# Earlier GpSimd staging for the next trip in the attention and delta-rule phases

A Trainium2 kernel in raw Bass, reviewed for correctness before it was run.

## The reference

~~~python
import math
import jax, jax.numpy as jnp
from jax import lax
import numpy as np
D_MODEL = 1024
BATCH = 1
SEQ = 512
DEPTH = 1
ATTN_HEADS = 16
ATTN_KV_HEADS = 4
ATTN_HEAD_DIM = 64
ATTN_Q_WIDTH = ATTN_HEADS * ATTN_HEAD_DIM
ATTN_KV_WIDTH = ATTN_KV_HEADS * ATTN_HEAD_DIM
WINDOW = 128
ATTN_BLOCK = 128
DN_HEADS = 8
DN_KEY_DIM = 128
DN_VAL_DIM = 128
DN_QK_WIDTH = DN_HEADS * DN_KEY_DIM
DN_V_WIDTH = DN_HEADS * DN_VAL_DIM
DN_CONV = 4
DN_CONV_CH = 2 * DN_QK_WIDTH + DN_V_WIDTH
DN_CHUNK = 64
PEER_HEADS = 8
PEER_N_KEYS = 128
PEER_N_EXPERTS = PEER_N_KEYS * PEER_N_KEYS
PEER_HALF = 128
PEER_QUERY_DIM = 2 * PEER_HALF
PEER_TOPK = 16
PEER_TOKEN_BLOCK = 128
IN_SIZES = (ATTN_Q_WIDTH, ATTN_KV_WIDTH, ATTN_KV_WIDTH,
            DN_QK_WIDTH, DN_QK_WIDTH, DN_V_WIDTH, DN_V_WIDTH, DN_HEADS, DN_HEADS,
            D_MODEL, D_MODEL)
IN_COLS = sum(IN_SIZES)
EPS = 1e-6
NEG = -1e30
kernel_name = 'hybrid_swa_gdn_peer_block'
def rms_norm(x, gain):
    xf = x.astype(jnp.float32)
    y = xf * lax.rsqrt(jnp.mean(xf * xf, axis=-1, keepdims=True) + EPS)
    return (y * gain.astype(jnp.float32)).astype(x.dtype)
def l2_norm(x):
    xf = x.astype(jnp.float32)
    return xf * lax.rsqrt(jnp.sum(xf * xf, axis=-1, keepdims=True) + EPS)
def split_points():
    pts, acc = [], 0
    for s in IN_SIZES[:-1]:
        acc += s
        pts.append(acc)
    return pts
def causal_depthwise_conv(x, w):
    k_len, ch = w.shape
    return lax.conv_general_dilated(
        x, w[:, None, :].astype(x.dtype), window_strides=(1,), padding=[(k_len - 1, 0)],
        dimension_numbers=('NWC', 'WIO', 'NWC'), feature_group_count=ch)
def sliding_window_attention(q, k, v, sinks):
    b, s = q.shape[:2]
    nb = s // ATTN_BLOCK
    grp = ATTN_HEADS // ATTN_KV_HEADS
    qb = q.reshape(b, nb, ATTN_BLOCK, ATTN_KV_HEADS, grp, ATTN_HEAD_DIM)
    def with_prev(t):
        t = t.reshape(b, nb, ATTN_BLOCK, ATTN_KV_HEADS, ATTN_HEAD_DIM)
        prev = jnp.pad(t[:, :-1], ((0, 0), (1, 0), (0, 0), (0, 0), (0, 0)))
        return jnp.concatenate([prev, t], axis=2)
    kk, vv = with_prev(k), with_prev(v)
    scores = jnp.einsum('bnqhgd,bnkhd->bnhgqk', qb, kk).astype(jnp.float32) * (ATTN_HEAD_DIM ** -0.5)
    qi = jnp.arange(ATTN_BLOCK)[:, None]
    kj = jnp.arange(2 * ATTN_BLOCK)[None, :]
    rel = qi + ATTN_BLOCK - kj
    band = (rel >= 0) & (rel < WINDOW)
    blk = jnp.arange(nb)[:, None, None]
    mask = band[None] & ((blk > 0) | (kj >= ATTN_BLOCK)[None])
    scores = jnp.where(mask[None, :, None, None], scores, NEG)
    sink = jnp.broadcast_to(sinks.astype(jnp.float32).reshape(1, 1, ATTN_KV_HEADS, grp, 1, 1),
                            scores.shape[:-1] + (1,))
    probs = jax.nn.softmax(jnp.concatenate([scores, sink], axis=-1), axis=-1)[..., :-1]
    out = jnp.einsum('bnhgqk,bnkhd->bnqhgd', probs.astype(v.dtype), vv)
    return out.reshape(b, s, ATTN_Q_WIDTH)
def gated_delta_rule(q, k, v, g, beta):
    b, s, h, dk = q.shape
    dv = v.shape[-1]
    nc, cl = s // DN_CHUNK, DN_CHUNK
    def chunks(t):
        return t.astype(jnp.float32).reshape(b, nc, cl, h, t.shape[-1]).transpose(0, 3, 1, 2, 4)
    qc = chunks(q) * (dk ** -0.5)
    kc, vc = chunks(k), chunks(v)
    betac = beta.astype(jnp.float32).reshape(b, nc, cl, h).transpose(0, 3, 1, 2)
    gc = jnp.cumsum(g.astype(jnp.float32).reshape(b, nc, cl, h).transpose(0, 3, 1, 2), axis=-1)
    k_beta = kc * betac[..., None]
    v_beta = vc * betac[..., None]
    tril = jnp.tril(jnp.ones((cl, cl), dtype=bool))
    strict = jnp.tril(jnp.ones((cl, cl), dtype=bool), -1)
    diff = gc[..., :, None] - gc[..., None, :]
    decay = jnp.where(tril, jnp.exp(jnp.where(tril, diff, 0.0)), 0.0)
    a_low = jnp.where(strict, jnp.einsum('bhncd,bhnsd->bhncs', k_beta, kc) * decay, 0.0)
    eye = jnp.eye(cl, dtype=jnp.float32)
    t_mat = lax.linalg.triangular_solve(eye + a_low, jnp.broadcast_to(eye, a_low.shape),
                                        left_side=True, lower=True)
    u = jnp.einsum('bhncs,bhnse->bhnce', t_mat, v_beta)
    w = jnp.einsum('bhncs,bhnsd->bhncd', t_mat, k_beta * jnp.exp(gc)[..., None])
    qk = jnp.einsum('bhncd,bhnsd->bhncs', qc, kc) * decay
    def step(state, inp):
        q_i, k_i, u_i, w_i, g_i, qk_i = inp
        v_new = u_i - jnp.einsum('bhcd,bhde->bhce', w_i, state)
        o = (jnp.einsum('bhcd,bhde->bhce', q_i * jnp.exp(g_i)[..., None], state)
             + jnp.einsum('bhcs,bhse->bhce', qk_i, v_new))
        g_last = g_i[..., -1]
        state = (state * jnp.exp(g_last)[..., None, None]
                 + jnp.einsum('bhcd,bhce->bhde', k_i * jnp.exp(g_last[..., None] - g_i)[..., None], v_new))
        return state, o
    xs = tuple(jnp.moveaxis(t, 2, 0) for t in (qc, kc, u, w, gc, qk))
    state0 = jnp.zeros((b, h, dk, dv), jnp.float32)
    _, o = lax.scan(step, state0, xs)
    return o.transpose(1, 0, 3, 2, 4).reshape(b, s, h, dv)
def peer(xn, w_q, sub_keys, u_tab, v_tab):
    b, s, d = xn.shape
    q = (xn @ w_q).reshape(b, s, PEER_HEADS, 2, PEER_HALF)
    scores = jnp.einsum('bshpd,hpkd->bshpk', q, sub_keys).astype(jnp.float32)
    top_s, top_i = lax.top_k(scores, PEER_TOPK)
    cand_s = (top_s[..., 0, :, None] + top_s[..., 1, None, :]).reshape(b, s, PEER_HEADS, PEER_TOPK * PEER_TOPK)
    cand_i = (top_i[..., 0, :, None] * PEER_N_KEYS + top_i[..., 1, None, :]).reshape(b, s, PEER_HEADS, PEER_TOPK * PEER_TOPK)
    best_s, best_pos = lax.top_k(cand_s, PEER_TOPK)
    idx = jnp.take_along_axis(cand_i, best_pos, axis=-1)
    gate = jax.nn.softmax(best_s, axis=-1)
    n_tok = b * s
    nblk = n_tok // PEER_TOKEN_BLOCK
    sel = PEER_HEADS * PEER_TOPK
    xt = xn.reshape(nblk, PEER_TOKEN_BLOCK, d)
    it = idx.reshape(nblk, PEER_TOKEN_BLOCK, sel)
    gt = gate.reshape(nblk, PEER_TOKEN_BLOCK, sel).astype(xn.dtype)
    def block(args):
        xb, ib, gb = args
        ub = jnp.take(u_tab, ib, axis=0)
        vb = jnp.take(v_tab, ib, axis=0)
        hid = jax.nn.gelu(jnp.einsum('td,ted->te', xb, ub), approximate=False)
        return jnp.einsum('te,ted->td', hid * gb, vb)
    return lax.map(block, (xt, it, gt)).reshape(b, s, d)
def setup_inputs(seed: int = 0) -> dict:
    key = jax.random.key(seed)
    ks = jax.random.split(key, 22)
    L, D = DEPTH, D_MODEL
    def nrm(k, shape, scale):
        return jax.random.normal(k, shape, jnp.float32) * scale
    dt = jnp.exp(jax.random.uniform(ks[11], (L, DN_HEADS), jnp.float32,
                                    minval=math.log(1e-3), maxval=math.log(1e-1)))
    return {
        'x': nrm(ks[0], (BATCH, SEQ, D), 1.0),
        'c': nrm(ks[1], (BATCH, D), 1.0),
        'w_ada': nrm(ks[2], (L, D, 6 * D), 0.5 * D ** -0.5),
        'b_ada': nrm(ks[3], (L, 6 * D), 0.02),
        'norm1_gain': 1.0 + nrm(ks[4], (L, D), 0.02),
        'w_in': nrm(ks[5], (L, D, IN_COLS), D ** -0.5),
        'attn_q_norm': 1.0 + nrm(ks[6], (L, ATTN_HEAD_DIM), 0.02),
        'attn_k_norm': 1.0 + nrm(ks[7], (L, ATTN_HEAD_DIM), 0.02),
        'attn_sinks': nrm(ks[8], (L, ATTN_HEADS), 1.0),
        'dn_conv_w': nrm(ks[9], (L, DN_CONV, DN_CONV_CH), DN_CONV ** -0.5),
        'dn_a_log': jnp.log(jax.random.uniform(ks[10], (L, DN_HEADS), jnp.float32, minval=1.0, maxval=16.0)),
        'dn_dt_bias': dt + jnp.log(-jnp.expm1(-dt)),
        'dn_out_norm': 1.0 + nrm(ks[12], (L, DN_VAL_DIM), 0.02),
        'w_attn_branch': nrm(ks[13], (L, ATTN_Q_WIDTH, D), ATTN_Q_WIDTH ** -0.5),
        'w_dn_branch': nrm(ks[14], (L, DN_V_WIDTH, D), DN_V_WIDTH ** -0.5),
        'w_out': nrm(ks[15], (L, D, D), D ** -0.5),
        'norm2_gain': 1.0 + nrm(ks[16], (L, D), 0.02),
        'peer_w_q': nrm(ks[17], (L, D, PEER_HEADS * PEER_QUERY_DIM), D ** -0.5),
        'peer_sub_keys': nrm(ks[18], (L, PEER_HEADS, 2, PEER_N_KEYS, PEER_HALF), PEER_HALF ** -0.5),
        'peer_u': nrm(ks[19], (L, PEER_N_EXPERTS, D), D ** -0.5),
        'peer_v': nrm(ks[20], (L, PEER_N_EXPERTS, D), PEER_HEADS ** -0.5),
    }
def reference(x, c, w_ada, b_ada, norm1_gain, w_in, attn_q_norm, attn_k_norm, attn_sinks,
              dn_conv_w, dn_a_log, dn_dt_bias, dn_out_norm, w_attn_branch, w_dn_branch, w_out,
              norm2_gain, peer_w_q, peer_sub_keys, peer_u, peer_v):
    b, s, _ = x.shape
    for l in range(DEPTH):
        mod = jax.nn.silu(c) @ w_ada[l] + b_ada[l]
        shift1, scale1, gate1, shift2, scale2, gate2 = [m[:, None, :] for m in jnp.split(mod, 6, axis=-1)]
        h = rms_norm(x, norm1_gain[l]) * (1.0 + scale1) + shift1
        proj = h @ w_in[l]
        aq, ak, av, dq, dk, dv, dz, dbeta, dalpha, gate_a, gate_b = jnp.split(proj, split_points(), axis=-1)
        qa = rms_norm(aq.reshape(b, s, ATTN_HEADS, ATTN_HEAD_DIM), attn_q_norm[l])
        ka = rms_norm(ak.reshape(b, s, ATTN_KV_HEADS, ATTN_HEAD_DIM), attn_k_norm[l])
        va = av.reshape(b, s, ATTN_KV_HEADS, ATTN_HEAD_DIM)
        y_a = sliding_window_attention(qa, ka, va, attn_sinks[l]) @ w_attn_branch[l]
        qkv = jax.nn.silu(causal_depthwise_conv(jnp.concatenate([dq, dk, dv], axis=-1), dn_conv_w[l]))
        cq, ck, cv = jnp.split(qkv, [DN_QK_WIDTH, 2 * DN_QK_WIDTH], axis=-1)
        qd = l2_norm(cq.reshape(b, s, DN_HEADS, DN_KEY_DIM))
        kd = l2_norm(ck.reshape(b, s, DN_HEADS, DN_KEY_DIM))
        vd = cv.reshape(b, s, DN_HEADS, DN_VAL_DIM)
        beta = jax.nn.sigmoid(dbeta.astype(jnp.float32))
        g = -jnp.exp(dn_a_log[l].astype(jnp.float32)) * jax.nn.softplus(
            dalpha.astype(jnp.float32) + dn_dt_bias[l].astype(jnp.float32))
        od = gated_delta_rule(qd, kd, vd, g, beta).astype(x.dtype)
        od = rms_norm(od, dn_out_norm[l]) * jax.nn.silu(dz.reshape(b, s, DN_HEADS, DN_VAL_DIM))
        y_b = od.reshape(b, s, DN_V_WIDTH) @ w_dn_branch[l]
        mix = (jax.nn.sigmoid(gate_a) * y_a + jax.nn.sigmoid(gate_b) * y_b) @ w_out[l]
        x = x + gate1 * mix
        h2 = rms_norm(x, norm2_gain[l]) * (1.0 + scale2) + shift2
        x = x + gate2 * peer(h2, peer_w_q[l], peer_sub_keys[l], peer_u[l], peer_v[l])
    return x
_drawn_inputs = setup_inputs
def setup_inputs(seed=0):
    import zlib
    import numpy as np
    out = dict(_drawn_inputs(seed))
    spreads = {}
    factors = {'b_ada': 3.849,
     'norm1_gain': 8.0,
     'attn_q_norm': 8.0,
     'attn_k_norm': 8.0,
     'attn_sinks': 64.0,
     'dn_a_log': 4.375,
     'dn_out_norm': 23.546,
     'norm2_gain': 48.871}
    for name, (base, spread) in spreads.items():
        noise = np.random.default_rng([zlib.crc32(name.encode()), seed]).standard_normal(out[name].shape)
        drawn = base * np.exp(spread * noise) if base else spread * noise
        out[name] = __import__('jax').numpy.asarray(drawn.astype(out[name].dtype))
    for name, factor in factors.items():
        out[name] = (out[name] * factor).astype(out[name].dtype)
    return out
~~~

## The kernel before

This version passed the check below.

Parts that the change does not touch are left out, as marked.

~~~python
from contextlib import ExitStack
import concourse.bass as bass
from concourse import mybir
F32 = mybir.dt.float32
F32R = mybir.dt.float32r
I32 = mybir.dt.int32
U32 = mybir.dt.uint32
ALU = mybir.AluOpType
ACT = mybir.ActivationFunctionType
AX = mybir.AxisListType.X
P = 128
KB = 1024
SEQ = 512
D = 1024
KC = D // P
NT = SEQ // P
QW, KVW = 1024, 256
NH, NKV, HD = 16, 4, 64
DNH, DNK = 8, 128
DNW = DNH * DNK
CHUNK = 64
NCH = SEQ // CHUNK
COL_K = QW
COL_V = QW + KVW
COL_DN = QW + 2 * KVW
COL_Z = COL_DN + 3 * DNW
COL_BA = COL_Z + DNW
COL_GA = COL_BA + 2 * DNH
COL_GB = COL_GA + D
PH, NKEY, TOPK = 8, 128, 16
EPS = 1e-6
NEG = -1e30
LOWEST = -3.4e38
V_CHUNKS = (4, 5, 7, 3, 0, 6, 1, 2)
V_TERMS = [(k, x, y) for k in V_CHUNKS for x, y in ((1, 1), (0, 1), (1, 0))] + [(k, 0, 0) for k in V_CHUNKS]
LOG2E = 1.4426950408889634
LN2 = (0.693359375, -2.12194440e-4)
SLAB = 256
SLAB_BLOCKS = SLAB // P
BASE = 16640
# ... lines 41 to 57 left out
class Memory:
    def __init__(self, nc, ctx):
        self.nc, self.ctx = nc, ctx
        self.bank = [ctx.enter_context(nc.psum_tensor(f"bank{i}", [P, 512], F32)) for i in range(8)]
# ... lines 62 to 73 left out
    def sem(self, name):
        s = self.nc.alloc_semaphore(name)
# ... lines 76 to 99 left out
def phase_condition(nc, m, a, st):
# ... lines 101 to 123 left out
    N_SMALL = 13
    wada_v = a["w_ada"].rearrange("o (k p) n -> p (o k) n", p=P)
    w_in = a["w_in"].rearrange("o (k p) n -> p (o k) n", p=P)
    ADA_SLABS = 2 * D // 512
    with nc.Block() as block:
# ... lines 129 to 152 left out
        @block.gpsimd
        def _(pool):
            nc.gpsimd.memset(m.ident[:], 0.0).then_inc(s_iota, 1)
            nc.gpsimd.memset(m.ones[:], 1.0).then_inc(s_iota, 1)
            nc.gpsimd.memset(m.amask[:], 0.0).then_inc(s_iota, 1)
            nc.gpsimd.iota(xi[:], pattern=[[0, P]], base=0, channel_multiplier=1).then_inc(s_iota, 1)
            nc.gpsimd.iota(yi[:], pattern=[[1, P]], base=0, channel_multiplier=0).then_inc(s_iota, 1)
            pool.wait_ge(s_iota, 5)
            nc.gpsimd.affine_select(out=m.ident[:], in_=m.ident[:], compare_op=ALU.not_equal, fill=1.0, base=0,
                                    pattern=[[-1, P]], channel_multiplier=1).then_inc(s_ident, 1)
# ... lines 163 to 169 left out
        def _(pe):
# ... lines 171 to 173 left out
            pe.transpose(bank[2][:, 128:227], rowsB[:], m.ident[0:99, 0:99])
            pe.matmul(bank[3][:, 0:32], m.ones[0:1, :], par_row[:], start=True, stop=True).then_inc(s_rows, 1)
            pe.wait_ge(s_x, 16)
            for k in range(KC):
# ... lines 178 to 182 left out
            for k in range(KC):
                pe.wait_ge(s_sq, k + 1)
                last = pe.matmul(bank[6][:], m.ones[:], sq[:, k % 2, :], start=(k == 0), stop=(k == KC - 1))
                last.then_inc(s_ms, 1)
            pe.wait_ge(s_sc, 1)
# ... lines 188 to 304 left out
def phase_project(nc, m, a, st):
    acc = [m.at(f"conv_acc{i}", [P, SEQ], 96 + 2 * i) for i in range(2)]
    m.aq = m.at("aq", [P, 8, SEQ], 100)
    m.ak = m.at("ak", [P, NKV, SEQ], 116)
    m.av = m.at("av", [P, NT + 1, KVW], 201)
# ... lines 310 to 312 left out
    AQ, AK, DN, Z = 0, 4, 6, 18
    N = 22
    NV = KVW + 16
# ... lines 316 to 321 left out
    ADA = 4 * D // SLAB
# ... lines 323 to 327 left out
    with nc.Block() as block:
        @block.sync
        def _(sp):
            def cols(j):
                return w[:, :, bass.ds(j, SLAB)]
            every = slice(0, SLAB)
            for u in range(2):
# ... lines 335 to 346 left out
        @block.gpsimd
        def _(pool):
            c = Count(s_ada_own)
            nc.gpsimd.dma_start(ada_w[0][:], w_ada[:, :, 2 * D:2 * D + SLAB]).then_inc(s_ada_w[0], 16)
            nc.gpsimd.dma_start(ada_w[1][:], w_ada[:, :, 2 * D + SLAB:2 * D + 2 * SLAB]).then_inc(s_ada_w[1], 16)
            def chunk(i, u, first, last):
                pool.wait_ge(s_ada_w[u], i * 16 + 16)
                own(pool, c, nc.gpsimd.tensor_tensor(ada_w[u][:], ada_w[u][:], m.silu_c[:]
                                                     .rearrange("p (k o) -> p k o", o=1)
                                                     .to_broadcast([P, KC, SLAB]), ALU.mult))
                for n in (4, 2):
                    own(pool, c, nc.gpsimd.tensor_tensor(ada_w[u][:, 0:n, :], ada_w[u][:, 0:n, :],
                                                         ada_w[u][:, n:2 * n, :], ALU.add))
                if not first:
                    pool.wait_ge(s_ada_sum, i * 2 + (u - 1))
                nc.gpsimd.tensor_tensor(ada_acc[u][:], ada_w[u][:, 0, :], ada_w[u][:, 1, :], ALU.add)\
                    .then_inc(s_ada_acc, 1)
                if not last:
                    pool.wait_ge(s_ada_acc, i * 2 + (u + 1))
                    nc.gpsimd.dma_start(ada_w[u][:], w_ada[:, :, bass.ds(i * (2 * SLAB) + (2 * D + (u + 2) * SLAB), SLAB)])\
                        .then_inc(s_ada_w[u], 16)
            for u in range(2):
                chunk(0, u, True, False)
            n = c.n
            with pool.Fori(1, ADA // 2 - 1) as i:
                c.reg, c.per, c.n = i, n, 0
                for u in range(2):
# ... lines 374 to 378 left out
        def _(pe):
            st.multiply(pe, 0, 0, m.h_hi, m.h_lo, True)
            st.multiply(pe, 1, 1, m.h_hi, m.h_lo, True)
            with pe.Fori(1, 1 + ADA // 2) as i:
                for u in range(2):
                    st.multiply(pe, u, i * 2 + u, m.h_hi, m.h_lo, False)
                    pe.wait_ge(s_ada_acc, i * 2 + (u - 1))
                    for half in range(SLAB_BLOCKS):
                        last = pe.matmul(m.bank[4][:, bass.ds(i * 4 + (2 * u + half - 4), 1)],
                                         ada_acc[u][:, P * half:P * half + P], m.ones[:, 0:1], start=True, stop=True)
                    last.then_inc(s_ada_sum, 1)
            with pe.Fori(1 + ADA // 2, N // 2) as i:
# ... lines 391 to 403 left out
        def _(act):
# ... lines 405 to 409 left out
            for s in range(DN):
                for half in range(2):
                    b = 2 * s + half
                    dst = m.aq[:, b, :] if s < AK else m.ak[:, b - 8, :]
                    copy_out(b + 1, 0, s % 2, half, dst)
                n = s + 2
                st.split_hi(act, n % 2, n, 16 * (n // 2 + 1) + (48 if n >= AK else 0), False)
            with act.Fori(DN // 2, Z // 2) as i:
                for u in range(2):
                    for half in range(2):
                        act.wait_ge(s_conv, i * 4 + (2 * u + half + 1 - 2 * DN))
                        nc.scalar.activation(m.dn[:, bass.ds(i * 4 + (2 * u + half - 2 * DN), 1), :]
                                             .rearrange("p o n -> p (o n)"), acc[half][:], ACT.Silu).then_inc(st.read, 1)
                    st.split_hi(act, u, i * 2 + (u + 2), i * 16 + 80, False)
            act.wait_ge(s_ada_acc, ADA)
            with act.Fori(Z // 2, N // 2 - 1) as i:
                for u in range(2):
                    for half in range(2):
                        act.wait_ge(st.ready, i * 4 + (2 * u + half + 1))
                        nc.scalar.activation(m.z[:, bass.ds(i * 4 + (2 * u + half - 2 * Z), 1), :]
                                             .rearrange("p o n -> p (o n)"), m.bank[2 * u + half][:],
                                             ACT.Silu).then_inc(st.read, 1)
# ... lines 432 to 445 left out
        def _(dve):
# ... lines 447 to 449 left out
            def conv(half, bank, blk, b, first_two):
                dve.wait_ge(st.ready, b)
                if not first_two:
                    dve.wait_ge(st.read, blk + (2 * DN - 1))
                tap = lambda j: m.colB[:, bass.ds(blk + 24 * j, 1)]
                own(dve, c, nc.vector.tensor_scalar(acc[half][:], bank[:], tap(3), None, ALU.mult))
                for j in (2, 1, 0):
# ... lines 457 to 474 left out
                c.reg, c.per, c.n = i, 12, n - 12 * (DN // 2 + 1)
                pair(i, False)
            c.reg, c.n = None, n + 12 * (Z // 2 - DN // 2 - 1)
            for s in range(Z + 1, N):
                st.split_lo(dve, s % 2, s)
            dve.wait_ge(s_ada_sum, ADA)
            own(dve, c, nc.vector.tensor_tensor(m.mod[:, 16:48], m.bank[4][:, 0:32], m.colA[:, 40:72], ALU.add))
            own(dve, c, nc.vector.tensor_scalar(m.scaled2[:], m.mod[:, 32:32 + KC], 1.0, None, ALU.add))
            own(dve, c, nc.vector.tensor_tensor(m.scaled2[:], m.scaled2[:], m.colA[:, 16:16 + KC], ALU.mult))
            dve.wait_ge(s_vsplit, 1)
            nc.vector.tensor_tensor(v_lo[:], v_raw[:], v_hi[:].bitcast(F32), ALU.subtract).then_inc(s_vsplit, 1)
def phase_attend(nc, m, a):
    kn = m.at("kn", [P, NKV, SEQ + P], 48)
    sq = m.at("at_sq", [P, 2, SEQ], 58)
    krs = m.at("krs", [P, NKV, SEQ], 62)
    qs = m.at("qs", [P, 2, SEQ], 70)
    ks = m.at("ks", [P, SEQ + P], 74)
    vs = m.at("vs", [P, NT + 1, HD], 77)
    GRP = NH // NKV
    sc = [m.at(f"sc{i}", [P, GRP, 2 * P], 79 + 4 * i) for i in range(2)]
    pT = [m.at(f"pT{i}", [P, 2 * GRP, P], 87 + 4 * i) for i in range(2)]
    qrs = m.at("qrs", [P, NT, NH], 95)
    kgain = m.at("kgain", [P, 1], 95.5)
    nsink = m.at("nsink", [P, NH], 96)
    nm = [m.at(f"nm{i}", [P, GRP], 96.25 + i / 8) for i in range(2)]
    sd = [m.at(f"sd{i}", [P, GRP], 96.5 + i / 8) for i in range(2)]
    es = [m.at(f"es{i}", [P, GRP], 96.75 + i / 8) for i in range(2)]
    ssum = [m.at(f"ssum{i}", [P, GRP], 97 + i / 8) for i in range(2)]
    bank = m.bank
    STEPS = NT
    s_sq, s_ms, s_krs, s_ksqrt = m.sem("at_sq"), m.sem("at_ms"), m.sem("at_krs"), m.sem("at_ksqrt")
    s_qrs, s_qsqrt, s_prep = m.sem("at_qrs"), m.sem("at_qsqrt"), m.sem("at_prep")
    s_zero = m.sem("at_zero")
    s_stage, s_score, s_soft, s_exp = m.sem("at_stage"), m.sem("at_score"), m.sem("at_soft"), m.sem("at_exp")
    s_prob, s_turn, s_turned, s_o, s_out = (m.sem("at_prob"), m.sem("at_turn"), m.sem("at_turned"), m.sem("at_o"),
                                            m.sem("at_out"))
    with nc.Block() as block:
        @block.gpsimd
        def _(pool):
            nc.gpsimd.memset(kn[:, :, 0:P], 0.0).then_inc(s_zero, 1)
            nc.gpsimd.memset(m.av[:, 0, :], 0.0).then_inc(s_zero, 1)
            pool.wait_ge(s_prep, 1)
            pool.wait_ge(s_zero, 2)
            def stage(kv, first):
                if not first:
                    pool.wait_ge(s_o, kv * STEPS)
                nc.gpsimd.tensor_copy(qs[:], m.aq[:, bass.ds(kv * 2, 2), :])
                nc.gpsimd.tensor_copy(ks[:], kn[:, bass.ds(kv, 1), :].rearrange("p o n -> p (o n)"))
                nc.gpsimd.tensor_copy(vs[:], m.av[:, :, bass.ds(kv * HD, HD)]).then_inc(s_stage, 1)
            stage(0, True)
            with pool.Fori(1, NKV) as kv:
                stage(kv, False)
        @block.tensor
        def _(pe):
            for n in range(NKV + 8):
                pe.wait_ge(s_sq, n + 1)
                if n < NKV:
                    pe.matmul(bank[3 + n][:], m.same[:], sq[:, n % 2, :], start=True, stop=True).then_inc(s_ms, 1)
                else:
                    b = n - NKV
                    for t in range(NT):
                        last = pe.matmul(bank[2][:, NH * t + 2 * b:NH * t + 2 * b + 2], sq[:, n % 2, P * t:P * t + P],
                                         m.same[:, 0:P:HD], start=True, stop=True)
                    last.then_inc(s_ms, 1)
            def body(kv, first):
                pe.wait_ge(s_stage, kv + 1)
                def scores(n):
                    if not (first and n < 2):
                        pe.wait_ge(s_soft, kv * STEPS + (n - 1))
                    for h in range(2):
                        rows = slice(HD * h, HD * h + HD)
                        for b in range(2):
                            last = pe.matmul(bank[2 * (n % 2) + h][:, 2 * P * b:2 * P * b + 2 * P],
                                             qs[rows, b, P * n:P * n + P], ks[rows, P * n:P * n + 2 * P],
                                             start=True, stop=True)
                    last.then_inc(s_score, 1)
                def turn(n):
                    pe.wait_ge(s_prob, kv * STEPS + (n + 1))
                    if not (first and n < 1):
                        pe.wait_ge(s_turned, kv * STEPS + n)
                    for j in range(2 * GRP):
                        last = pe.transpose(bank[4 + j // GRP][:, P * (j % GRP):P * (j % GRP) + P],
                                            sc[n % 2][:, j // 2, P * (j % 2):P * (j % 2) + P], m.ident[:])
                    last.then_inc(s_turn, 1)
                def mix(n):
                    pe.wait_ge(s_turned, kv * STEPS + (n + 1))
                    if not (first and n < 2):
                        pe.wait_ge(s_out, kv * STEPS + (n - 1))
                    for q in range(GRP):
                        b, h = q // 2, q % 2
                        for j in range(2):
                            last = pe.matmul(bank[6 + n % 2][HD * h:HD * h + HD, P * b:P * b + P], vs[:, n + j, :],
                                             pT[n % 2][:, 2 * q + j, :], start=(j == 0), stop=(j == 1))
                    last.then_inc(s_o, 1)
                scores(0)
                scores(1)
                for n in range(STEPS):
                    turn(n)
                    if n + 2 < STEPS:
                        scores(n + 2)
                    mix(n)
            pe.wait_ge(s_prep, 1)
            body(0, True)
            with pe.Fori(1, NKV) as kv:
                body(kv, False)
        @block.scalar
        def _(act):
            for n in range(NKV + 8):
                if n >= 2:
                    act.wait_ge(s_ms, n - 1)
                src = m.ak[:, n, :] if n < NKV else m.aq[:, n - NKV, :]
                nc.scalar.activation(sq[:, n % 2, :], src, ACT.Square).then_inc(s_sq, 1)
            for n in range(NKV):
                act.wait_ge(s_krs, n + 1)
                nc.scalar.activation(krs[:, n, :], krs[:, n, :], ACT.Sqrt).then_inc(s_ksqrt, 1)
            act.wait_ge(s_qrs, 1)
            nc.scalar.activation(qrs[:], qrs[:], ACT.Sqrt).then_inc(s_qsqrt, 1)
            def body(kv, first):
                def exps(n):
                    act.wait_ge(s_soft, kv * STEPS + (n + 1))
                    for h in range(GRP):
                        nc.scalar.activation(sc[n % 2][:, h, :], sc[n % 2][:, h, :], ACT.Exp, bias=nm[n % 2][:, h:h + 1],
                                             accum_out=ssum[n % 2][:, h:h + 1])
                    nc.scalar.activation(es[n % 2][:], sd[n % 2][:], ACT.Exp).then_inc(s_exp, 1)
                def turned(n):
                    act.wait_ge(s_turn, kv * STEPS + (n + 1))
                    if not (first and n < 2):
                        act.wait_ge(s_o, kv * STEPS + (n - 1))
                    for b in range(2):
                        last = nc.scalar.activation(pT[n % 2][:, GRP * b:GRP * b + GRP, :],
                                                    bank[4 + b][:].rearrange("p (j n) -> p j n", j=GRP), ACT.Copy)
                    last.then_inc(s_turned, 1)
                exps(0)
                for n in range(STEPS):
                    if n + 1 < STEPS:
                        exps(n + 1)
                    turned(n)
            body(0, True)
            with act.Fori(1, NKV) as kv:
                body(kv, False)
        @block.vector
        def _(dve):
            c = Count(m.sem("at_dve"))
            own(dve, c, nc.vector.tensor_tensor(kgain[:], m.colB[:, 97:98], m.colB[:, 98:99], ALU.mult))
            own(dve, c, nc.vector.tensor_scalar(kgain[:], kgain[:], float(HD) ** -0.5, None, ALU.mult))
            nc.vector.tensor_scalar(nsink[:], m.par[:, 0:NH], -1.0, None, ALU.mult)
# ... lines 621 to 626 left out
            for n in range(NKV):
                dve.wait_ge(s_ksqrt, n + 1)
                own(dve, c, nc.vector.reciprocal(krs[:, n, :], krs[:, n, :]))
                own(dve, c, nc.vector.scalar_tensor_tensor(kn[:, n, P:], m.ak[:, n, :], kgain[:, 0:1], krs[:, n, :],
                                                           ALU.mult, ALU.mult))
            dve.wait_ge(s_qsqrt, 1)
            own(dve, c, nc.vector.reciprocal(qrs[:], qrs[:]))
            nc.vector.engine_nop().then_inc(s_prep, 1)
            def body(kv, first):
                def soft(n):
                    dve.wait_ge(s_score, kv * STEPS + (n + 1))
                    if not (first and n < 2):
                        dve.wait_ge(s_turn, kv * STEPS + (n - 1))
                    for q in range(GRP):
                        b, h = q // 2, q % 2
                        ins = nc.vector.scalar_tensor_tensor(
                            sc[n % 2][:, q, :], bank[2 * (n % 2) + h][:, 2 * P * b:2 * P * b + 2 * P],
                            qrs[:, n, bass.ds(kv * GRP + q, 1)], m.amask[:, min(n, 1), :], ALU.mult, ALU.add)
                    own(dve, c, ins)
                    own(dve, c, nc.vector.tensor_reduce(nm[n % 2][:], sc[n % 2][:], AX, ALU.max, negate=True))
                    own(dve, c, nc.vector.tensor_tensor(nm[n % 2][:], nm[n % 2][:], nsink[:, bass.ds(kv * GRP, GRP)],
                                                        ALU.min))
                    nc.vector.tensor_tensor(sd[n % 2][:], nm[n % 2][:], nsink[:, bass.ds(kv * GRP, GRP)],
                                            ALU.subtract).then_inc(s_soft, 1)
                def prob(n):
                    dve.wait_ge(s_exp, kv * STEPS + (n + 1))
                    own(dve, c, nc.vector.tensor_tensor(es[n % 2][:], es[n % 2][:], ssum[n % 2][:], ALU.add))
                    own(dve, c, nc.vector.reciprocal(es[n % 2][:], es[n % 2][:]))
# ... lines 655 to 658 left out
                def out(n):
                    dve.wait_ge(s_o, kv * STEPS + (n + 1))
                    nc.vector.tensor_copy(m.aq[:, bass.ds(kv * 2, 2), P * n:P * n + P],
                                          bank[6 + n % 2][:, 0:2 * P].rearrange("p (b n) -> p b n", b=2)).then_inc(s_out, 1)
                soft(0)
                for n in range(STEPS):
                    if n + 1 < STEPS:
                        soft(n + 1)
                    prob(n)
                    if n >= 1:
                        out(n - 1)
                out(STEPS - 1)
            per = 5 * STEPS
            body(0, True)
            n = c.n
# ... lines 674 to 677 left out
def phase_delta(nc, m, a):
    G = 4
# ... lines 680 to 683 left out
    AT, QKT = m.at("AT", full, 80), m.at("QKT", full, 84)
    sq = m.at("dn_sq", [P, 2 * DNH, P], 80)
    kbg, kdec, vb = m.at("kbg", full, 88), m.at("kdec", full, 92), m.at("vb", full, 96)
    inv, invT, prod = m.at("inv", full, 116), m.at("invT", full, 120), m.at("prod", full, 124)
    u, wT = m.at("u", full, 192), m.at("wT", full, 196)
    vnew = m.at("vnew", full, 60)
    S = m.at("states", [P, DNH, DNK], 200)
    q_sq = m.at("od_sq", [P, 2, SEQ], 48)
    frs = m.at("od_rs", [P, DNH, SEQ], 56)
    sm = 13.5
    gs, bs = m.at("gs", [P, DNH], sm), m.at("bs", [P, DNH], sm + 1 / 32)
    ms, r = m.at("dn_ms", [P, 16], sm + 2 / 32), m.at("dn_r", [P, 16], sm + 4 / 32)
    ex, ee = m.at("ex", [P, 32], sm + 6 / 32), m.at("ee", [P, 32], sm + 10 / 32)
    cf = m.at("cf", [P, 5, DNH], sm + 14 / 32)
    beta, g = m.at("beta", [P, NT, DNH], sm + 20 / 32), m.at("g", [P, NT, DNH], sm + 24 / 32)
    t1, t2, t3 = (m.at(f"dn_t{i}", [P, NT, DNH], sm + 28 / 32 + i / 8) for i in range(3))
    na = m.at("na", [P, DNH], sm + 1.5)
    er, ef = m.at("exp_r", [P, DNH], 204.75), m.at("exp_f", [P, DNH], 204.75 + 1 / 32)
    en = m.at("exp_n", [P, DNH], 204.75 + 2 / 32, I32)
    gcn = m.at("gcn", [P, NT, DNH], sm + 1.5 + 1 / 32)
    sel = m.at("sel", [P, P], 204)
    last2 = m.at("last2", [P, 1], 204.5)
    gT = m.at("gT", [DNH, SEQ], 52)
    run = m.at("run", [DNH, SEQ], 54)
    off = m.at("off", [DNH, SEQ // 16], 56)
    keep16, keep4 = m.at("keep16", [DNH, SEQ], 58), m.at("keep4", [DNH, SEQ // 16], 60)
    bank = m.bank
    names = ("prep0 prep1 prep stage sq small ms ex rt e nat natev G coef diff edec E Es bck kb bq1 q1 bq2 qg KK AT QK "
             "QKT P Pm Q D uw uwe wS vn o oe st S f0 gT gTd gc gn fs fm fe fr").split()
    z = {n: m.sem("dn_" + n) for n in names}
    with nc.Block() as block:
        def loop(eng, body, count=None, per=0):
            body(0, True)
            if count is not None:
                n = count.n
                count.per = per
            with eng.Fori(1, NT) as t:
                if count is not None:
                    count.reg, count.n = t, n - per
                body(t, False)
            if count is not None:
                assert count.n == n, (count.n - n, per)
                count.reg, count.n = None, n + per * (NT - 1)
        @block.gpsimd
        def _(pool):
            nc.gpsimd.memset(S[:], 0.0).then_inc(z["prep0"], 1)
            nc.gpsimd.memset(keep16[:], 1.0).then_inc(z["prep0"], 1)
            nc.gpsimd.memset(keep4[:], 1.0).then_inc(z["prep0"], 1)
            pool.wait_ge(z["prep0"], 3)
            nc.gpsimd.memset(keep16[:, 0:SEQ:16], 0.0).then_inc(z["prep0"], 1)
            nc.gpsimd.memset(keep4[:, 0:SEQ // 16:4], 0.0).then_inc(z["prep0"], 1)
            pool.wait_ge(z["prep"], 1)
            def body(t, first):
                if not first:
                    pool.wait_ge(z["o"], t * 2)
                tok = bass.ds(t * P, P)
                nc.gpsimd.tensor_copy(gs[:], gcn[:, bass.ds(t, 1), :].rearrange("p o h -> p (o h)"))
                nc.gpsimd.tensor_copy(bs[:], beta[:, bass.ds(t, 1), :].rearrange("p o h -> p (o h)"))
                nc.gpsimd.tensor_copy(kTs[:], m.dn[:, DNH:2 * DNH, tok])
                nc.gpsimd.tensor_copy(vTs[:], m.dn[:, 2 * DNH:3 * DNH, tok]).then_inc(z["stage"], 1)
                eye = m.ident[:].rearrange("p (o n) -> p o n", o=1).to_broadcast([P, DNH, P])
                nc.gpsimd.tensor_copy(inv[:], eye)
                nc.gpsimd.tensor_copy(invT[:], eye).then_inc(z["stage"], 1)
                for h in range(2):
                    hs = slice(G * h, G * h + G)
                    pool.wait_ge(z["E"], t * 2 + (h + 1))
                    nc.gpsimd.tensor_tensor(Es[:, hs, :], E[:, hs, :],
                                            m.strict[:].rearrange("p (o n) -> p o n", o=1).to_broadcast([P, G, P]),
                                            ALU.mult).then_inc(z["Es"], 1)
            loop(pool, body)
        @block.tensor
        def _(pe):
            def body(t, first):
                if not first:
                    pe.wait_ge(z["S"], t * 2)
                    pe.wait_ge(z["oe"], t * 2)
                pe.wait_ge(z["sq"], t + 1)
                for j in range(2 * DNH):
                    pe.matmul(bank[0][:, j:j + 1], sq[:, j, :], m.ones[:, 0:1], start=True, stop=True)
                pe.wait_ge(z["stage"], t * 2 + 1)
                pe.matmul(bank[0][:, 24:32], sel[:], gs[:], start=True, stop=True)
                for c in range(2):
                    end = CHUNK * (c + 1) - 1
                    last = pe.matmul(bank[0][:, 32 + 8 * c:40 + 8 * c],
                                     m.ident[:, end:end + 1].to_broadcast([P, P]), gs[:], start=True, stop=True)
                last.then_inc(z["small"], 1)
                for src, b in ((kTs, 2), (vTs, 4)):
                    for h in range(DNH):
                        last = pe.transpose(bank[b + h // G][:, P * (h % G):P * (h % G) + P], src[:, h, :], m.ident[:])
                last.then_inc(z["nat"], 1)
                def spread(b, col, rhs, done):
                    for h in range(DNH):
                        last = pe.matmul(bank[b + h // G][:, P * (h % G):P * (h % G) + P],
                                         col[:, h:h + 1].to_broadcast([P, P]), rhs, start=True, stop=True)
                    last.then_inc(done, 1)
                spread(6, gs, m.ident[:], z["G"])
                pe.wait_ge(z["coef"], t + 1)
                pe.wait_ge(z["natev"], t + 1)
                spread(2, cf[:, 0, :], m.ident[:], z["bck"])
                spread(4, cf[:, 1, :], m.ident[:], z["bq1"])
                pe.wait_ge(z["diff"], t * 2 + 2)
                spread(6, cf[:, 2, :], m.ident[:], z["bq2"])
                for h in range(DNH):
                    if h % G == 0:
                        pe.wait_ge(z["kb"], t * 2 + (h // G + 1))
                    last = pe.matmul(bank[2 + h // G][:, P * (h % G):P * (h % G) + P], kTs[:, h, :], kb[:, h, :],
                                     start=True, stop=True)
                    if h % G == G - 1:
                        last.then_inc(z["KK"], 1)
                for h in range(DNH):
# ... lines 794 to 797 left out
                    if h % G == G - 1:
                        last.then_inc(z["QK"], 1)
                pe.wait_ge(z["qg"], t * 2 + 2)
                pe.wait_ge(z["ex"], t + 1)
                pe.wait_ge(z["stage"], t * 2 + 2)
                for l in range(6):
                    for q in range(2):
# ... lines 805 to 808 left out
                        for h in range(G * q, G * q + G):
                            last = pe.matmul(bank[q][:, P * (h % G):P * (h % G) + P], AT[:, h, :], inv[:, h, :],
                                             start=True, stop=True)
                        last.then_inc(z["P"], 1)
# ... lines 813 to 821 left out
                for q in range(2):
                    pe.wait_ge(z["D"], t * 12 + (11 + q))
                    for h in range(G * q, G * q + G):
                        cols = slice(P * (h % G), P * (h % G) + P)
                        pe.matmul(bank[4 + q][:, cols], invT[:, h, :], vb[:, h, :], start=True, stop=True)
                        last = pe.matmul(bank[q][:, cols], kbg[:, h, :], invT[:, h, :], start=True, stop=True)
                    last.then_inc(z["uw"], 1)
                for c in range(2):
                    rows = slice(CHUNK * c, CHUNK * c + CHUNK)
# ... lines 831 to 864 left out
            for n in range(DNH):
                pe.wait_ge(z["fs"], n + 1)
                if n >= 2:
                    pe.wait_ge(z["fe"], n - 1)
                pe.matmul(bank[n % 2][:], m.ones[:], q_sq[:, n % 2, :], start=True, stop=True).then_inc(z["fm"], 1)
        @block.scalar
        def _(act):
# ... lines 872 to 874 left out
            def body(t, first):
                tok = bass.ds(t * P, P)
                act.wait_ge(z["stage"], t * 2 + 1)
                nc.scalar.activation(sq[:, DNH:, :], kTs[:], ACT.Square)
# ... lines 879 to 885 left out
                for h in range(DNH):
                    kn = bank[2 + h // G][:, P * (h % G):P * (h % G) + P]
                    vn = bank[4 + h // G][:, P * (h % G):P * (h % G) + P]
                    nc.scalar.activation(kbg[:, h, :], kn, ACT.Copy, scale=cf[:, 3, h:h + 1])
                    nc.scalar.activation(kdec[:, h, :], kn, ACT.Copy, scale=cf[:, 4, h:h + 1])
                    last = nc.scalar.activation(vb[:, h, :], vn, ACT.Copy, scale=bs[:, h:h + 1])
                last.then_inc(z["natev"], 1)
                for q in range(2):
                    hs = slice(G * q, G * q + G)
                    act.wait_ge(z["diff"], t * 2 + (q + 1))
                    nc.scalar.activation(diff[:, hs, :], diff[:, hs, :], ACT.Exp).then_inc(z["edec"], 1)
                act.wait_ge(z["uw"], t * 2 + 2)
                for q in range(2):
                    hs = slice(G * q, G * q + G)
# ... lines 900 to 902 left out
                for c in range(2):
                    act.wait_ge(z["o"], t * 2 + (c + 1))
                    nc.scalar.activation(m.carry[:], m.ones[:, 0:1], ACT.Copy)
                    nc.scalar.activation(m.dn[:, 0:DNH, bass.ds(t * P + CHUNK * c, CHUNK)],
                                         bank[4][:].rearrange("p (h n) -> p h n", h=DNH), ACT.Copy).then_inc(z["oe"], 1)
            loop(act, body)
# ... lines 909 to 917 left out
        def _(dve):
            c = Count(m.sem("dn_dve"))
            v = nc.vector
            own(dve, c, v.tensor_tensor(t2[:], m.ba[:, :, DNH:16],
                                        m.par[:, 24:32].rearrange("p (o h) -> p o h", o=1).to_broadcast([P, NT, DNH]),
                                        ALU.add))
            own(dve, c, v.tensor_scalar(t1[:], t2[:], -1.0, None, ALU.mult))
# ... lines 925 to 950 left out
            own(dve, c, v.tensor_scalar(na[:], na[:], -2.0, None, ALU.mult))
            v.tensor_tensor(g[:], g[:], na[:].rearrange("p (o h) -> p o h", o=1).to_broadcast([P, NT, DNH]),
                            ALU.mult).then_inc(z["gT"], 1)
            own(dve, c, v.tensor_tensor(last2[:], m.ident[:, CHUNK - 1:CHUNK], m.ident[:, P - 1:P], ALU.add))
# ... lines 955 to 962 left out
            v.tensor_tensor(run4[:, :, 1:4, :], run4[:, :, 1:4, :],
                            off4[:, :, 0:3, :].to_broadcast([DNH, NCH, 3, 16]), ALU.add).then_inc(z["gc"], 1)
            dve.wait_ge(z["gn"], 1)
            v.tensor_copy(gcn[:], bank[1][:, 0:NT * DNH].rearrange("p (t h) -> p t h", t=NT)).then_inc(z["prep"], 1)
            def body(t, first):
                tok = bass.ds(t * P, P)
                dve.wait_ge(z["small"], t + 1)
                if not first:
# ... lines 971 to 1013 left out
                for q in range(2):
                    dve.wait_ge(z["QK"], t * 2 + (q + 1))
                    dve.wait_ge(z["E"], t * 2 + (q + 1))
                    by(q, QKT, E[:, G * q:G * q + G, :], 4, z["QKT"])
                for l in range(6):
                    for q in range(2):
                        dve.wait_ge(z["P"], t * 12 + (2 * l + q + 1))
                        by(q, prod, m.level[:, l:l + 1, :].to_broadcast([P, G, P]), 0, z["Pm"])
                    for q in range(2):
                        hs = slice(G * q, G * q + G)
                        dve.wait_ge(z["Q"], t * 12 + (2 * l + q + 1))
                        if l < 5:
                            v.tensor_tensor(inv[:, hs, :], inv[:, hs, :],
                                            bank[2 + q][:].rearrange("p (h n) -> p h n", h=G), ALU.subtract)
                        v.tensor_tensor(invT[:, hs, :], invT[:, hs, :],
# ... lines 1029 to 1058 left out
def phase_mix(nc, m, a):
    st = Stream(m, "mx", (164, 192), (148, 80))
    at, od = m.aq, m.z
    at_hi, at_lo = m.at("at_hi", [P, KC, SEQ], 48, F32R), m.at("at_lo", [P, KC, SEQ], 64, F32R)
    od_hi, od_lo = m.at("od_hi", [P, KC, SEQ], 116, F32R), m.at("od_lo", [P, KC, SEQ], 132, F32R)
# ... lines 1064 to 1074 left out
    NB, OUT, WQ, N = 4, 16, 20, 28
# ... lines 1076 to 1082 left out
    with nc.Block() as block:
        @block.sync
        def _(sp):
# ... lines 1086 to 1094 left out
            with sp.Fori(0, (N - WQ) // 2) as i:
                col = [sp.snap(i * (2 * SLAB) + u * SLAB) for u in range(2)]
                for u in range(2):
                    src = w_q[:, :, bass.ds(col[u], SLAB)]
                    st.load(sp, i + WQ // 2, u, False, [(every, src)])
        @block.tensor
# ... lines 1101 to 1232 left out
def phase_choose(nc, m, a):
    NP = 2 * PH
# ... lines 1235 to 1250 left out
    with nc.Block() as block:
# ... lines 1252 to 1304 left out
        def _(dve):
# ... lines 1306 to 1321 left out
            def tile(t, u, first):
# ... lines 1323 to 1345 left out
                v.tensor_tensor(best[:], best[:], gsum[:].rearrange("p (h o) -> p h o", o=1)
                                .to_broadcast([P, PH, TOPK]), ALU.subtract).then_inc(z["ge"], 1)
                dve.wait_ge(z["g"], t + 1)
                own(dve, c, v.tensor_reduce(gsum[:], best[:], AX, ALU.add))
# ... lines 1350 to 1363 left out
def phase_gates(nc, m, a):
    TB = 32
    GT = 4
    Q = TB // GT
    A = [m.at(f"hot_i{i}", [P, GT, P], 48 + 2 * i) for i in range(2)]
    B = [m.at(f"hot_j{i}", [P, GT, P], 52 + 2 * i) for i in range(2)]
# ... lines 1370 to 1374 left out
    NB = SEQ // TB
# ... lines 1376 to 1434 left out
def phase_experts(nc, m, a, out):
    GB = 4
    NG = NKEY // GB
# ... lines 1438 to 1459 left out
    NI = NG // 2
# ... lines 1461 to 1627 left out
def kernel_program(nc, a, out):
    with ExitStack() as ctx:
        m = Memory(nc, ctx)
        constants(nc, m)
        m.xT_dram = nc.dram_tensor("xT_keep", [P, KC * SEQ], F32, kind="Internal").ap()
# ... lines 1633 to 1642 left out
        m.g_dram = nc.dram_tensor("gates", [NKEY // 4, P, SEQ, 4], F32, kind="Internal").ap()
        phase_gates(nc, m, a)
        phase_experts(nc, m, a, out)
_INS = ['x', 'c', 'w_ada', 'b_ada', 'norm1_gain', 'w_in', 'attn_q_norm', 'attn_k_norm', 'attn_sinks', 'dn_conv_w',
        'dn_a_log', 'dn_dt_bias', 'dn_out_norm', 'w_attn_branch', 'w_dn_branch', 'w_out', 'norm2_gain', 'peer_w_q',
        'peer_sub_keys', 'peer_u', 'peer_v']
def kernel(**inputs):
# ... lines 1650 to 1655 left out
    for name in _INS:
        a = _np.ascontiguousarray(inputs[name])
        arrays[f"in_{name}_dram"] = a
        args[name] = nc.dram_tensor(f"in_{name}_dram", a.shape, _mybir.dt.from_np(a.dtype), kind="ExternalInput").ap()
    out = nc.dram_tensor("out_0_dram", (1, SEQ, D), _mybir.dt.from_np(_np.dtype("float32")), kind="ExternalOutput").ap()
# ... lines 1661 to 1664 left out
~~~

## The change

The GpSimd staging copies that feed each trip of the attention and delta loops should run while the previous trip is still finishing. Each group of copies now waits only for the last reader of its own buffers. In attention, `qs` and `ks` are refilled once the score matmuls are done, and `vs` once the value matmuls are done, with two `s_stage` increments per trip. In the delta phase, the token slices are refilled after `QK`, and the identity seeds `inv` and `invT` are rewritten after `uw`.

~~~diff
--- before.py
+++ after.py
@@ -516,11 +516,13 @@
             pool.wait_ge(s_prep, 1)
             pool.wait_ge(s_zero, 2)
             def stage(kv, first):
                 if not first:
+                    pool.wait_ge(s_score, kv * STEPS)
+                nc.gpsimd.tensor_copy(qs[:], m.aq[:, bass.ds(kv * 2, 2), :])
+                nc.gpsimd.tensor_copy(ks[:], kn[:, bass.ds(kv, 1), :].rearrange("p o n -> p (o n)")).then_inc(s_stage, 1)
+                if not first:
                     pool.wait_ge(s_o, kv * STEPS)
-                nc.gpsimd.tensor_copy(qs[:], m.aq[:, bass.ds(kv * 2, 2), :])
-                nc.gpsimd.tensor_copy(ks[:], kn[:, bass.ds(kv, 1), :].rearrange("p o n -> p (o n)"))
                 nc.gpsimd.tensor_copy(vs[:], m.av[:, :, bass.ds(kv * HD, HD)]).then_inc(s_stage, 1)
             stage(0, True)
             with pool.Fori(1, NKV) as kv:
                 stage(kv, False)
@@ -536,9 +538,9 @@
                         last = pe.matmul(bank[2][:, NH * t + 2 * b:NH * t + 2 * b + 2], sq[:, n % 2, P * t:P * t + P],
                                          m.same[:, 0:P:HD], start=True, stop=True)
                     last.then_inc(s_ms, 1)
             def body(kv, first):
-                pe.wait_ge(s_stage, kv + 1)
+                pe.wait_ge(s_stage, kv * 2 + 1)
                 def scores(n):
                     if not (first and n < 2):
                         pe.wait_ge(s_soft, kv * STEPS + (n - 1))
                     for h in range(2):
@@ -571,8 +573,10 @@
                 for n in range(STEPS):
                     turn(n)
                     if n + 2 < STEPS:
                         scores(n + 2)
+                    if n == 0:
+                        pe.wait_ge(s_stage, kv * 2 + 2)
                     mix(n)
             pe.wait_ge(s_prep, 1)
             body(0, True)
             with pe.Fori(1, NKV) as kv:
@@ -734,16 +738,19 @@
             nc.gpsimd.memset(keep4[:, 0:SEQ // 16:4], 0.0).then_inc(z["prep0"], 1)
             pool.wait_ge(z["prep"], 1)
             def body(t, first):
                 if not first:
-                    pool.wait_ge(z["o"], t * 2)
+                    pool.wait_ge(z["QK"], t * 2)
                 tok = bass.ds(t * P, P)
                 nc.gpsimd.tensor_copy(gs[:], gcn[:, bass.ds(t, 1), :].rearrange("p o h -> p (o h)"))
                 nc.gpsimd.tensor_copy(bs[:], beta[:, bass.ds(t, 1), :].rearrange("p o h -> p (o h)"))
                 nc.gpsimd.tensor_copy(kTs[:], m.dn[:, DNH:2 * DNH, tok])
                 nc.gpsimd.tensor_copy(vTs[:], m.dn[:, 2 * DNH:3 * DNH, tok]).then_inc(z["stage"], 1)
                 eye = m.ident[:].rearrange("p (o n) -> p o n", o=1).to_broadcast([P, DNH, P])
-                nc.gpsimd.tensor_copy(inv[:], eye)
+                if not first:
+                    pool.wait_ge(z["uw"], t * 2)
+                nc.gpsimd.tensor_tensor(inv[:], eye, m.ones[:].rearrange("p (o n) -> p o n", o=1)
+                                        .to_broadcast([P, DNH, P]), ALU.mult)
                 nc.gpsimd.tensor_copy(invT[:], eye).then_inc(z["stage"], 1)
                 for h in range(2):
                     hs = slice(G * h, G * h + G)
                     pool.wait_ge(z["E"], t * 2 + (h + 1))
~~~

## The check

The check is the build for the chip, then a run in the instruction-level simulator with its race detector on. The run must end, and the outputs must be finite and agree with the reference within bounds. The ways it can end:

A. it passes
B. a data race: two accesses to the same memory (SBUF, PSUM or DRAM) that nothing orders, a PSUM bank conflict among them
C. a semaphore race: a wait that different increments can meet, or an increment or clear that is not ordered with a wait and can change what the wait sees
D. deadlock or hang: instructions wait on each other for ever, whether the build finds the cycle, the simulator stops, or the run times out
E. NaN or inf turns up in an output or on the way
F. wrong values: finite, but they differ from the reference by more than the check allows
G. a read of memory that was never written or still holds another tile's data, or an access out of bounds
H. the build refuses the kernel: no space, an operand or instruction that the hardware rules do not allow, or a check of the builder such as low-precision accumulation
I. the chip stops the program with an error

## The review, before the run

**Attention: `qs` and `ks`.** Only `scores(n)` on TensorE reads them. Each call ends in `last.then_inc(s_score, 1)`, and the TensorE page of the Trainium skill says matmuls complete in program order. There are `STEPS` = 4 increments per trip, so `pool.wait_ge(s_score, kv * STEPS)` means every score of trips 0..kv-1 has read its operands. Safe.

**Attention: `vs`.** It is read only in `mix`. The pool still waits `s_o >= kv * STEPS` before the copy, and PE waits `s_stage >= kv * 2 + 2` before `mix(0)`. Safe.

**`s_stage` counts.** Trip kv brings the count to 2kv+1 (`ks`) and 2kv+2 (`vs`). PE waits for exactly those values, starting with 1 and 2 in trip 0. Only the pool increments it, in program order, so no other increment can meet a wait.

**Attention sources.** `stage(kv)` reads `m.aq` blocks 2kv and 2kv+1. The DVE's `out` of trip kv-1 writes blocks 2kv-2 and 2kv-1, which are disjoint. `kn` and `m.av` are fixed after `s_prep` and `s_zero`. Banks 0–3 are still guarded by `s_soft`.

**Attention deadlock.** The pool in trip kv needs scores and mixes of trip kv-1 only, and PE issues all of them without needing trip kv's staging. No cycle.

**Delta: `gs`, `bs`, `kTs`, `vTs` rewritten after `QK >= 2t`.** `QK` rises by two per trip.
- PE readers are the `sel` and `ident` matmuls, both transposes, `spread(6, gs, ...)`, `KK` and `QK`. All are at or before `QK` in PE order.
- ACT reads `kTs` for `sq` and `bs` for `vb`. PE waits `sq` and `natev` before `QK`.
- DVE reads for the coefficients, `diff` and `kb` are covered by PE's waits on `coef`, `diff` (2t+2) and `kb`, all ahead of the `QK` matmuls.
- The copies read the k and v blocks of `m.dn`; ACT's `oe` write touches only `0:DNH`.

**Delta: the dropped `o` edge.** `stage` formerly implied that the previous trip's `o` was finished, and `sq` (80–88) overlays `AT` and `QKT`. ACT writes `sq` straight after `act.wait_ge(z["stage"], t * 2 + 1)`, which could have hit `QKT` while `o` reads it. ACT's own previous trip ends with `act.wait_ge(z["o"], t * 2 + (c + 1))`; for c = 1 that is the 2t needed. PE opens each trip with its own waits on `S` and `oe`, and DVE follows through `small`. Closed.

**Delta: `inv` and `invT`.** PE's level matmuls read them and DVE updates them. `uw` for q = 1 is issued only after `D` reaches 12t+12, so `uw >= 2t` at the next trip covers all six levels, both DVE updates, and the `uw` reads of `invT`. PE waits `stage >= 2t+2` before the levels. The pool may already have raised `stage` to 2t+3 by then, which a ≥ wait tolerates, since one engine makes the increments in order.

**`Es`.** It is written after `E` of the same trip, which DVE produces after its `AT` reads of the previous trip. Safe.

**The new `tensor_tensor` seed.** Identity times ones is exact. `m.ones` is 128 wide, and the broadcast has the form already used for `m.strict`. It has no increment of its own, but `invT` behind it on the same queue has, as before.

**Delta deadlock.** `QK` of trip t-1 needs the token slices of trip t-1, and `uw` needs `Es` and seeds of trip t-1 too, all of which the pool issued earlier.

**Least trusted place.** The addresses of `kTs` and `vTs` are not shown, while `vnew` is placed at 60 amid the phase's buffers. If `vTs` shared that slot, the copy after `QK` would land on a live `vnew`. The old wait on `o` alone would probably not have protected the state-update read of `vnew` either, if that read follows `o`, and the old version passed. `vnew` more likely overlays a DVE-written operand that is dead by then. The PE lines of the two-chunk loop are also unseen, but nothing in the visible code suggests they read `gs`, `kTs` or `invT`.

Chances: A 87%, B 6%, C 1%, D 2%, E 0.5%, F 1.5%, G 0.5%, H 1%, I 0.5%.

Forecast: A

## The result

The version passed the check.

## Which parts matter

Each of these was run through the same check:

- the change without its part at lines 520 to 522 (from `pool.wait_ge(s_o, kv * STEPS)`) of the kernel before: deadlocked ("DeadlockException: Deadlock detected! / simulate(): machine quiescent with 17 timeline(s) still parked — deadlock: /   core 0 I-10211: parked on SemWait { wait: SyncWait { sync_type: semaphore, id: 153, ant_name: Some("at_o"), wait_mode: sem_ge_reg, wait_value: None, wait_reg: Some("Pool_tmp_1706") }, receive_overhead_ns: 8 }")
- the change without its part at lines 540 to 540 (from `pe.wait_ge(s_stage, kv + 1)`) of the kernel before: failed with a data race ("RaceCondition: Single-core race (core 0) / READ(ks_1674) without proper synchronization with prior op WRITE(ks_1674) which is Pool instruction #102, but this READ is only synchronized with Pool instructions through #100. / Prior Instruction I-1718 :  PL TensorCopy out=[dt.float32@ks_1674_set:[[640, 128], [1, 640]]] in=[dt.float32@kn_1670_set:R[Pool_tmp_1723][[2560, 128], [1, 640]]]  update:S[at_stage]++1")
- the change without its part at lines 738 to 738 (from `pool.wait_ge(z["o"], t * 2)`) of the kernel before: passed the check

## Why

The version passes. The attention half rests on a count and the delta half on buffer lifetimes.

**Attention, `ks` and `qs`.** The pool refills them after `pool.wait_ge(s_score, kv * STEPS)`. Only `scores(n)` reads them, and each call adds one to `s_score`, four per trip, so the waits for 4, 8 and 12 mean the scores of all earlier trips are done. In the other direction, trip kv brings `s_stage` to 2kv+1 after `ks` and 2kv+2 after `vs`. PE waits for exactly these: 1 and 2, 3 and 4, 5 and 6, 7 and 8.

The run that kept `pe.wait_ge(s_stage, kv + 1)` shows the slip. At kv = 1 it asks for 2, which the `vs` copy of `stage(0)` already supplies, so trip 1's scores need not wait for trip 1's `ks`. The tool reported a `READ(ks_1674)` not synchronised with the pool's write. That write reads `kn` at a register offset, so it belongs to the pool's `Fori` body and not to `stage(0)`.

**Attention, `vs` and the cycle.** PE runs `scores(0)`, `scores(1)`, `turn(0)`, `scores(2)`, then `pe.wait_ge(s_stage, kv * 2 + 2)`, then `mix(0)`. Only the mixes read `vs`, and only they raise `s_o`. In the passing version the second increment of trip 0 comes from `stage(0)`, which waits for no mix.

The run with the old staging body gave one increment per trip. In it, `stage(0)` brought `s_stage` to 1. PE then stopped at its wait for 2, ahead of `mix(0)`. The pool's next increment was in `stage(1)`, behind `pool.wait_ge(s_o, kv * STEPS)`, a wait for 4 while `s_o` was 0. Each waited for the other, and the tool names `at_o` on a pool register. So the two increments and the two PE waits must change together. Leaving out only the wait before `mix(0)`, or only the `s_score` wait, was not run.

**Delta, the token slices.** `pool.wait_ge(z["QK"], t * 2)` replaces the wait on `o`. `QK` rises by two per trip. On PE the visible readers of `gs` and `kTs`, and the waits on `sq`, `coef`, `natev`, `diff` and `kb`, all come at or before `QK`. The run that kept the wait on `o` passed too. That part is therefore not needed for correctness, and the full version passed this check with the earlier wait.

**Delta, the lost ordering.** `sq` lies at 80 over `AT` and `QKT`. ACT fills its upper half after the first `stage` increment, which no longer implies that `o` is finished. ACT's own loop supplies the order: its previous trip ended with `act.wait_ge(z["o"], t * 2 + (c + 1))` at c = 1, which is 2t for the trip that follows.

**Delta, `inv` and `invT`.** `pool.wait_ge(z["uw"], t * 2)` now protects them. In the previous trip the second `uw` group waits for that trip's twelfth `D`, and follows all level matmuls in PE order. With the `QK` wait and without this one, the pool could overwrite the seeds while the levels still use them; not run. The new product with `m.ones` gives the same identity values; the old copy in its place was not run either.

Some readers, and the addresses of `kTs` and `vTs`, are in lines left out. There the clean run is the evidence.

## On a chip

Nothing shown ran on a chip, so the gain in time is unmeasured. The SBUF page of the Trainium skill says a VectorE instruction with two SBUF inputs contends with a GpSimd one that reads SBUF; the staging can now overlap more of the previous trip and one seed has become a two-input `tensor_tensor`, so part of the overlap may be lost to that port.

## The review in hindsight

The review was right. In attention, the deciding step was counting `s_stage` as 2kv+1 and 2kv+2 against the two PE waits. The two failing runs confirm that this count carries the change: the stale threshold `kv + 1` races on `ks`, and a single increment per trip deadlocks.

In the delta phase, the deciding step was asking what else the old wait on `o` had ordered, finding that `sq` overlays `AT` and `QKT`, and closing it with ACT's own wait on `o` at the end of its trip.

Its least trusted place, a possible overlap of `vTs` with `vnew`, caused no failure: the race detector was clean, though the addresses are still not shown. The remark that `vnew` "more likely overlays a DVE-written operand" was a guess that nothing shown confirms.

## What to carry to other kernels

When one staging increment is split into two, recount every wait on that semaphore: an old threshold can be met by the previous trip's second increment, which here raced on `ks`. Check too that the increment which meets a consumer's wait does not sit behind a producer's wait for work that follows that consumer's wait, which deadlocked here when one increment per trip was left. When a wait is moved earlier, list what the old one ordered indirectly, including buffers that overlay one another, and find the line that still orders each.
